# A change to a kernel

A Trainium2 kernel in Tile. Each change is traced through the code before it is run; then its result is given, and at the end why.

## The inputs

From the reference program:

~~~python
D_MODEL = 2048
BATCH = 1
SEQ = 512
DEPTH = 1
CTX_LEN = 256
GRID_W = 64
HEAD_DIM = 128
ATT_W = (3 * D_MODEL) // 4
N_Q_HEADS = ATT_W // HEAD_DIM
N_KV_HEADS = 4
Q_PER_KV = N_Q_HEADS // N_KV_HEADS
KV_W = N_KV_HEADS * HEAD_DIM
FNET_W = D_MODEL // 4
N_FNET_GROUPS = 4
FNET_GROUP = FNET_W // N_FNET_GROUPS
ROPE_THETA = 10000.0
ROPE_AXIS_DIM = HEAD_DIM // 2
ROPE_NFREQ = ROPE_AXIS_DIM // 2
Q_BLOCK = 128
EPS = 1e-6
OFF_Q = 0
OFF_K = OFF_Q + ATT_W
OFF_V = OFF_K + KV_W
OFF_ZA = OFF_V + KV_W
OFF_UB = OFF_ZA + ATT_W
OFF_ZB = OFF_UB + FNET_W
OFF_GA = OFF_ZB + FNET_W
OFF_GB = OFF_GA + D_MODEL
IN_W = OFF_GB + D_MODEL
R_ZA = 0
R_UB = OFF_UB - OFF_ZA
R_ZB = OFF_ZB - OFF_ZA
R_GA = OFF_GA - OFF_ZA
R_GB = OFF_GB - OFF_ZA
kernel_name = "hybrid_gqa_fnet_gated_dit_block"
_drawn_inputs = setup_inputs
def setup_inputs(seed: int = 0) -> dict:
    key = jax.random.key(seed)
    ks = jax.random.split(key, 16)
    f32 = jnp.float32
    nrm = lambda k, shape, s: jax.random.normal(k, shape, f32) * s
    return {
        "x": nrm(ks[0], (BATCH, SEQ, D_MODEL), 1.0),
        "c": nrm(ks[1], (BATCH, D_MODEL), 1.0),
        "ctx": nrm(ks[2], (BATCH, CTX_LEN, D_MODEL), 1.0),
        "c_ctx": nrm(ks[3], (D_MODEL,), 1.0),
        "w_ada": nrm(ks[4], (DEPTH, D_MODEL, 3 * D_MODEL), D_MODEL ** -0.5),
        "b_ada": nrm(ks[5], (DEPTH, 3 * D_MODEL), 0.01),
        "norm_g": 1.0 + nrm(ks[6], (DEPTH, D_MODEL), 0.01),
        "w_in": nrm(ks[7], (DEPTH, D_MODEL, IN_W), D_MODEL ** -0.5),
        "q_norm_g": 1.0 + nrm(ks[8], (DEPTH, HEAD_DIM), 0.01),
        "k_norm_g": 1.0 + nrm(ks[9], (DEPTH, HEAD_DIM), 0.01),
        "w_proj_a": nrm(ks[10], (DEPTH, ATT_W, D_MODEL), ATT_W ** -0.5),
        "w_proj_b": nrm(ks[11], (DEPTH, FNET_W, D_MODEL), FNET_W ** -0.5),
        "w_out": nrm(ks[12], (DEPTH, D_MODEL, D_MODEL), D_MODEL ** -0.5),
        "final_g": 1.0 + nrm(ks[13], (D_MODEL,), 0.01),
    }
def setup_inputs(seed=0):
    import zlib
    import numpy as np
    out = dict(_drawn_inputs(seed))
    spreads = {}
    factors = {'ctx': 5.043,
     'b_ada': 8.0,
     'norm_g': 8.0,
     'q_norm_g': 8.0,
     'k_norm_g': 8.0,
     'final_g': 5.567}
    for name, (base, spread) in spreads.items():
        noise = np.random.default_rng([zlib.crc32(name.encode()), seed]).standard_normal(out[name].shape)
        drawn = base * np.exp(spread * noise) if base else spread * noise
        out[name] = __import__('jax').numpy.asarray(drawn.astype(out[name].dtype))
    for name, factor in factors.items():
        out[name] = (out[name] * factor).astype(out[name].dtype)
    return out
~~~

## The kernel

This version passes the check below. Parts that the changes do not touch are left out, as marked.

~~~python
from contextlib import ExitStack
import numpy as np
import concourse.bass as bass
import concourse.tile as tile
from concourse import mybir
from concourse._compat import with_exitstack
from concourse.masks import make_identity
F32 = mybir.dt.float32
F32R = mybir.dt.float32r
ACT = mybir.ActivationFunctionType
ALU = mybir.AluOpType
AX = mybir.AxisListType
PSUM = bass.MemoryType.PSUM
DRAM = bass.MemoryType.DRAM
P = 128
D = 2048
T = 512
C = 256
KK = D // P
HD = 128
NH = 12
NKV = 4
GQ = NH // NKV
NKEY = T + C
KT = NKEY // P
EPS = 1e-6
GRID = 64
THETA = 10000.0
O_Q, O_K, O_V, O_ZA, O_UB, O_ZB, O_GA, O_GB, IN_W = 0, 1536, 2048, 2560, 4096, 4608, 5120, 7168, 9216
START = [O_UB + P * i for i in range(4)] + [O_ZB + P * i for i in range(4)]
NS = len(START)
GROUPS = [(0, 1), (1, 1), (2, 2), (4, 4), (8, 4), (12, 4)]
RAW = 4
HL, MORE_HL = 3, 2
FORMS = ("Z5", "S2", "S3", "S4")
CHAIN = ((0, 0), (0, 1), (1, 1), (1, 0))
PRODUCTS = (("P1", "A11", 0, "a"), ("Q5", "Z5", 1, "b"), ("P2", "A12", ((1, 0),), "a"), ("Q6", "S2", 2, "b"),
            ("P7", "S3", ((0, 0),), "c"), ("Q3", "S4", ((1, 1),), "b"), ("Q4", "A22", 3, "c"))
ONE_GROUP = ("P1", "Q5", "P2", "Q6", "P7", "Q3", "Q4")
OUT_GROUP = ("P1", "P2", "Q5", "Q6", "P7", "Q3", "Q4")
BY_DVE_GATES, BY_DVE_OUT = (1,), ()
KINDS = ("qz", "qz", "qz", "gate", "gate", "kv", "gate", "gate")
NQZ, KV = 3, 5
LAST = len(KINDS) - 1
CTX_FORMS = ("A11", "Z5", "A12", "A22", "S3", "S2", "S4")
def context_piece(g, name, pc):
    n = 28 * (g - NQZ) + 4 * ONE_GROUP.index(name) + pc
    if n % 2 == 0 and 0 <= n < 8:
        return "cn", n // 2
    if n % 10 == 4 and 14 <= n < 54:
        return "cr", n // 10 - 1
CHUNKS = (0, 2, 1, 3)
P7_BY_DMA = (9,)
MORE_RAWS = {"Q5": 1, "P2": 2}
BRANCH_A, BRANCH_B = (0, 1, 2, 3, 4, 5), (6, 7)
def between(g, name, pc):
    f, ready = {"P1": ("Z5", True), "Q5": ("S3", True), "P2": ("S2", pc > 1), "Q6": ("S4", False),
                "P7": ("S4", True)}.get(name, (None, True))
    return [(f, pc % 2, ready)] if f and g == 0 and (pc > 1 or name == "P2") else []
XCH = [(0, 2), (2, 2), (4, 4), (8, 4), (12, 2), (14, 2)]
def start_pieces():
    off, r = 0, []
    for kb, nk in GROUPS:
        per = 8 // nk
        new = [(kb, nk, t, min(per, NS - t)) for t in range(0, NS, per)]
        if kb == 0:
            new = [(0, 1, 0, 2), (0, 1, 2, 6)]
        for p in new:
            cols = p[1] * p[3] * P
            r.append((off, cols) + p)
            off += cols * P
    return r
@with_exitstack
def block_kernel(ctx, tc, xT, ctx_rows, ctx_toks, x, c_row, w_ss, w_gate, vecs, qkg, rope, dft_c, dft_s,
                 w_start, w_g, w_pab, w_o, final_g, out):
    nc = tc.nc
    sb = lambda name, bufs=1, side="left": ctx.enter_context(tc.tile_pool(name=name, bufs=bufs, side=side))
    def region(name, side="left", **kw):
        st = ExitStack()
        return st, st.enter_context(tc.tile_pool(name=name, bufs=1, side=side, **kw))
    const = sb("const")
    hm = sb("hm", KK)
    wp = sb("wp")
    fm = ctx.enter_context(tc.tile_pool(name="fm", bufs=1, reuse_waits="tile"))
    whole = {}
    for n, f in enumerate(("S3", "Z5")):
        for h in range(2):
            whole[f, h] = fm.tile([P, 4, 256], F32, tag=f"s{2 * n + h}", bufs=1, name=f"{f}{h}")
    dsc = ctx.enter_context(tc.tile_pool(name="dsc", bufs=1, space=DRAM))
    gs = dsc.tile([KK, P], F32, name="gs")
    k_d = dsc.tile([KT, P, 4 * P], F32, name="k_d")
    cf_d = dsc.tile([4, P, 7, 2, P], F32, name="cf_d")
    v_d = dsc.tile([NKV, P, KT, HD], F32, name="v_d")
    q_d = dsc.tile([NQZ, 4, P, 4 * P], F32, name="q_d")
    z_d = dsc.tile([NH, P, 4, HD], F32, name="z_d")
    b_d = dsc.tile([2, P, 2, T], F32, name="b_d")
    g_d = dsc.tile([2, 2, 4, P, 1024], F32, name="g_d")
    pss, ps = region("ps", None, space=PSUM)
    cnt = [0]
    def uid(s):
        cnt[0] += 1
        return f"{s}{cnt[0]}"
    turns = {}
    def slot(pool, shape, dt=F32):
        n = turns[pool] = turns.get(pool, -1) + 1
        return pool.tile([P] + list(shape), dt, tag=f"s{n % KK}", bufs=1, name=uid("s"))
    def hm_tile(shape, dt, name):
        return slot(hm, shape[1:], dt)
    def bank(shape=(P, 512)):
        return ps.tile(list(shape), F32, tag="b1", bufs=4, name=uid("pb"))
    def bank2():
        return ps.tile([P, 512], F32, tag="b2", bufs=2, name=uid("pd"))
    def bank3():
        return ps.tile([P, 512], F32, tag="b3", bufs=2, name=uid("pc"))
    def split_from(src, hi, lo):
        nc.scalar.activation(hi, src, ACT.Copy)
        return nc.vector.tensor_tensor(lo, src, hi.bitcast(F32), op=ALU.subtract)
    todo, ahead, added = [], [], []
    chain, left = [], [0] * 4
    raw_pools, hl_pools = [(wp, RAW, "raw", RAW)], [wp] * HL
    class Piece:
        def __init__(self, key, parts, cols, n, kind="wp", stage=None, pc=0, nxt=None, dst=None, off=False, plus=None):
            self.key, self.parts, self.cols, self.n, self.kind = key, parts, cols, n, kind
            self.stage, self.pc, self.nxt, self.dst = stage, pc, nxt, dst
            self.raws, self.out, self.aside, self.off, self.plus = [], None, False, off, plus
    def stream(key, src, *a, **k):
        todo.append(Piece(key, src if isinstance(src, list) else [src], *a, **k))
    def start_load():
        e = todo[0]
        if callable(e):
            if e():
                todo.pop(0)
                return True
            return False
        used = [p for a in ahead for p, _ in a.raws]
        free = [p for p in raw_pools for _ in range(p[1] - used.count(p))]
        if len(e.parts) > len(free) or e.stage == 0 and (not chain or left[e.pc]):
            return False
        todo.pop(0)
        for p, src in zip(free, e.parts):
            raw = p[0].tile([P, 1024], F32, tag=p[2], bufs=p[3], name=uid("wr"))[:, : e.cols]
            if callable(src):
                src(raw)
            else:
                nc.sync.dma_start(raw if len(src.shape) == 2 else raw.rearrange("p (i j c) -> p i j c", i=4, j=2), src)
            e.raws.append((p, raw))
        if e.plus is not None:
            nc.gpsimd.dma_start(raw, e.plus, accum_op=ALU.add)
        if e.stage == 0:
            nc.sync.dma_start(chain[e.pc], e.first)
            left[e.pc] = 1
        ahead.append(e)
        return True
    def load_turned(dst, src, g):
        for c in range(4):
            n = P * g + 32 * c
            blocks = src[:, :, n : n + 32].rearrange("t (a i) j -> i (t a) j", a=4)
            nc.sync.dma_start(dst[32 * c : 32 * c + 32].rearrange("i (u j) -> i u j", j=32), blocks)
    def load_more():
        while todo and len(ahead) < 8 + len(added) and start_load():
            pass
    class Halves:
        def __init__(self, parts):
            self.parts = parts
        def __getitem__(self, i):
            return self.parts[i[1]]
    def int_tiles(n):
        return [Halves([pairs[2 * n + k][i][:, :, 256:] for k in range(2)]) for i in range(2)]
    def hl_tiles():
        hl_pools.append(hl_pools.pop(0))
        pool = hl_pools[-1]
        if isinstance(pool, tuple):
            return [slot_tile(p, (1024,), F32R) for p in pool]
        if isinstance(pool, int):
            return int_tiles(pool)
        return [pool.tile([P, 1024], F32R, tag=t, bufs=hl_pools.count(pool), name=uid("w" + t)) for t in ("hi", "lo")]
    last_split = [None]
    def split_piece(e):
        if e.out is not None or e.kind == "raw":
            return
        raws = [r for _, r in e.raws]
        src = raws.pop(0) if e.stage is None else chain[e.pc]
        for r in raws:
            nc.vector.tensor_tensor(src, src, r, op=ALU.add)
        if e.off:
            nc.vector.tensor_tensor(src, chain[e.pc], src, op=ALU.subtract)
        hi, lo = e.dst() if e.dst else hl_tiles()
        if isinstance(hi, Halves):
            for k in range(2):
                split_from(src[:, 512 * k : 512 * k + 512].rearrange("p (a c) -> p a c", a=2), hi.parts[k], lo.parts[k])
        else:
            hi, lo = hi[:, : e.cols], lo[:, : e.cols]
            last_split[0] = split_from(src, hi, lo)
        if e.nxt is not None:
            nc.gpsimd.dma_start(chain[e.pc], e.nxt, accum_op=ALU.add)
        if e.stage == 3:
            left[e.pc] = 0
        r = lambda t: t if isinstance(t, Halves) else t.rearrange("p (n m) -> p n m", n=e.n)
        e.out = (r(hi), r(lo))
    def get(key):
        load_more()
        turn = [e for e in ahead if not e.aside]
        assert turn[0].key == key, (turn[0].key, key)
        for n, e in enumerate(turn[: len(hl_pools)]):
            if e.off and n > 2:
                break
            split_piece(e)
        load_more()
        e = turn[0]
        ahead.remove(e)
        free.extend(p[0::2] for p, _ in e.raws if p in retired)
        return e.raws[0][1] if e.kind == "raw" else e.out
    def get_aside(key):
        while not any(e.key == key for e in ahead):
            assert start_load(), key
        e = next(e for e in ahead if e.key == key)
        ahead.remove(e)
        return e.raws[0][1]
    free, retired, home = [], [], {}
    def slot_tile(p, shape, dt):
        return p[0].tile([P] + list(shape), dt, tag=p[1], bufs=1, name=uid("s"))
    def take(shape, dt=F32, pool=None):
        p = next((p for p in free if p[0] is pool), free[0])
        free.remove(p)
        t = slot_tile(p, shape, dt)
        home[id(t)] = p, t
        return t
    def give(*ts):
        free.extend(home.pop(id(t))[0] for t in ts)
    def mm3(o, ah, al, bh, bl, start, stop, cont=False):
        nc.tensor.matmul(o, ah, bh, start=start, stop=False, skip_group_check=cont)
        nc.tensor.matmul(o, ah, bl, start=False, stop=False, skip_group_check=cont)
        nc.tensor.matmul(o, al, bh, start=False, stop=stop, skip_group_check=cont)
    ident = const.tile([P, P], F32, name="ident")
    make_identity(nc, ident)
    ones = const.tile([P, P], F32, name="ones")
    nc.vector.memset(ones, 1.0)
    mhalf = const.tile([P, 16], F32, name="mhalf")
    nc.vector.memset(mhalf, -0.5)
    eps_t = const.tile([P, 1], F32, name="eps_t")
    nc.vector.memset(eps_t, EPS)
    small = const.tile([P, 6 * KK], F32, name="small")
    nc.sync.dma_start(small, vecs)
    cvt, bada, ng = small[:, : 2 * KK], small[:, 2 * KK : 5 * KK], small[:, 5 * KK :]
    bsc1 = const.tile([P, KK], F32, name="bsc1")
    nc.vector.tensor_scalar(bsc1, bada[:, KK : 2 * KK], 1.0, None, op0=ALU.add)
    shift = const.tile([P, KK, 2], F32, name="shift")
    gain = const.tile([P, KK, 2], F32, name="gain")
    gcol = const.tile([P, KK], F32, name="gcol")
    gparts = const.tile([P, 2 * KK], F32, name="gparts")
# ... lines 251 to 260 left out
    def tiles(key):
        new = [take((1024,), F32R) for _ in range(2)]
        kept.setdefault(key, []).extend(new)
        return new
    def stream_product(name, g, w, by_dve):
        what = next(p[2] for p in PRODUCTS if p[0] == name)
        for pc in range(4):
            key = (name, g, pc)
            part = lambda i: w[CHAIN[i][0], CHAIN[i][1], pc]
            if name == "P7" and g in P7_BY_DMA:
                stream(key, [part(1)], 1024, 2, pc=pc, plus=part(2))
            elif isinstance(what, tuple):
                off = name == "P7"
                stream(key, [w[a, b, pc] for a, b in what], 1024, 2, pc=pc, nxt=part(3) if off else None, off=off)
            else:
                stream(key, [part(what)] if what in by_dve else [], 1024, 2, stage=what, pc=pc,
                       nxt=part(what + 1) if what < (3 if g in P7_BY_DMA else 2) and what + 1 not in by_dve else None)
                todo[-1].first = part(0)
    flat = lambda v: v.rearrange("p t c -> p (t c)")
    def stream_keys(g):
        stream(("K", g), lambda w: load_turned(w, k_d, g), NKEY, 1, dst=lambda: tiles(g))
        stream(("V", g), flat(v_d[g]), NKEY, KT, dst=lambda: tiles(g))
    which_ctx = [0]
    def ctx_tiles():
        which_ctx[0] ^= 1
        return int_tiles(which_ctx[0])
    DONE = {"P2": (0, 0), "P7": (1, 1), "Q3": (0, 1), "Q4": (1, 0)}
    for g in range(LAST + 1):
        for name in ONE_GROUP:
# ... lines 290 to 295 left out
            for pc in range(4):
                p = context_piece(g, name, pc)
                if p:
                    src, cols = (ctx_toks[p[1]], 1024) if p[0] == "cn" else (ctx_rows[p[1]], 4 * C)
                    stream(p, src, cols, 1, "raw")
                    todo.insert(len(todo) - 4 + pc, todo.pop())
    for i in range(2):
        stream(("b", i), flat(b_d[i]), 1024, 2, dst=lambda: tiles("b"))
    for n, j in enumerate(CHUNKS):
        for pc in BRANCH_B:
            stream(("pab", j, pc), w_pab[j, pc], 1024, 2)
        if n + 1 < NKV:
            stream_keys(n + 1)
    S = {}
    for n, j in enumerate(CHUNKS):
        for pc in BRANCH_A:
            stream(("pab", j, pc), w_pab[j, pc], 1024, 2)
# ... lines 313 to 317 left out
    for name in ONE_GROUP:
        stream_product(name, 9, w_o[0], BY_DVE_OUT)
        for when, (half, c) in {"P2": [(1, (0, 0))], "P7": [(0, (0, 1)), (1, (1, 1))], "Q3": [(0, (1, 0))]}.get(name, ()):
            stream(("x", half, c), flat(x[half, c]), 1024, 1, "raw")
            if not when:
                todo.insert(len(todo) - 5, todo.pop())
    pst, ppool = region("part", "right")
    part = ppool.tile([P, NS, T], F32, name="part")
    pt = lambda i: part[:, i, :]
    pa, pap = region("pa", "right")
    xt = pap.tile([P, KK, T], F32, name="xt")
    def wada_load(kb, h):
        w = pap.tile([P, 8, 256], F32, tag="wada", bufs=4, name=uid("wa"))
        (nc.gpsimd if kb > 1 else nc.sync).dma_start(w, w_ss[kb, :, 8 * h : 8 * h + 8, :])
        return w
    for a, n in XCH:
        nc.sync.dma_start(xt[:, a : a + n, :], xT[:, a : a + n, :])
    c2 = pap.tile([P, KK, 32], F32, name="c2")
    nc.vector.memset(c2, 0.0)
    rt = pap.tile([P, 1], F32, name="rt")
    ce = pap.tile([P, 2 * KK], F32, name="ce")
    nc.scalar.activation(ce, cvt, ACT.Exp, scale=-1.0)
    nc.scalar.activation(rt, ce[:, 0:1], ACT.Sqrt)
    nc.vector.tensor_scalar(ce, ce, 1.0, None, op0=ALU.add)
    nc.vector.reciprocal(ce, ce)
    nc.vector.tensor_tensor(c2[:, :, 0:2].rearrange("p k j -> p j k"),
                            cvt.rearrange("p (j k) -> p j k", j=2),
                            ce.rearrange("p (j k) -> p j k", j=2), op=ALU.mult)
    def token_norms():
        t = hm_tile([P, 2, T], F32, name=uid("nm"))
        pick, r = t[:, 0, :].rearrange("p (t c) -> p t c", t=4), t[:, 1, :P]
        nc.gpsimd.memset(pick, 0.0)
        for t in range(4):
            nc.gpsimd.memset(pick[32 * t : 32 * t + 1, t, :], 1.0)
        acc = bank2()
        for q in range(0, KK, 2):
            two = hm_tile([P, 2, T], F32, name=uid("sq"))
            a, b = two[:, 0, :], two[:, 1, :]
            nc.scalar.activation(a, xt[:, q, :], ACT.Square)
            if q in (4, 8, 10):
                nc.vector.tensor_tensor(b, xt[:, q + 1, :], xt[:, q + 1, :], op=ALU.mult)
            else:
                nc.scalar.activation(b, xt[:, q + 1, :], ACT.Square)
            nc.vector.tensor_tensor(a, a, b, op=ALU.add)
            nc.tensor.matmul(acc, ones, a, start=q == 0, stop=q == KK - 2)
        for t in range(4):
            k = slice(32 * t, 32 * t + 32)
            nc.scalar.activation(r[k], acc[k, t * P : t * P + P], ACT.Sqrt, bias=eps_t[k, 0:1], scale=1.0 / D)
        nc.vector.reciprocal(r, r)
        return pick, r
    def spread(pick, r):
        acc = bank3()
        for t in range(4):
            nc.tensor.matmul(acc[:, t * P : t * P + P], pick[:, t, :], r, start=True, stop=True)
        return acc
    wada = {(0, h): wada_load(0, h) for h in range(2)}
    while todo and len(ahead) < 3:
        start_load()
    wada.update({(1, h): wada_load(1, h) for h in range(2)})
    def make_h(hi, lo, src, rr, kb, j):
        tmp = src
        first = nc.vector.scalar_tensor_tensor(tmp, src, gain[:, kb, j : j + 1], rr, op0=ALU.mult, op1=ALU.mult)
        nc.scalar.activation(hi, tmp, ACT.Identity, bias=shift[:, kb, j : j + 1])
        second = nc.vector.scalar_tensor_tensor(lo, tmp, shift[:, kb, j : j + 1], hi.bitcast(F32),
                                                op0=ALU.add, op1=ALU.subtract)
        return first, second
    def matvec(acc, pieces):
        kk = 0
        for w in pieces:
            for k in range(w.shape[1]):
                j = kk % 4
                nc.tensor.matmul(acc[32 * j : 32 * j + 32, :256], c2[:, kk, :], w[:, k, :],
                                 start=kk < 4, stop=kk >= KK - 4)
                kk += 1
    def columns(acc, kb):
        o = pap.tile([P, 256], F32, tag="ada_o", bufs=2, name=uid("ado"))
        nc.scalar.copy(o, acc[:, :256])
        sp = acc[:, 256:]
        for i in range(2):
            turned = nc.tensor.transpose(sp[:, P * i : P * i + P], o[:, P * i : P * i + P], ident)
        if kb == 0:
            with tc.issue_after(turned.ins):
                rx0.append(spread(*norms))
            warm(3, o)
        r = pap.tile([P, 2, 2], F32, tag="ada_r", bufs=2, name=uid("adr"))
        nc.vector.tensor_reduce(r, sp.rearrange("p (h g r) -> p h r g", h=2, g=4)[:, :, 0:2, :], axis=AX.X, op=ALU.add)
        return r
    def warm(n, src):
        for _ in range(n):
            nc.tensor.matmul(wacc[:, :256], ones, src, start=True, stop=True)
    def start_work():
        def keep(dst, acc, first):
            if first:
                nc.scalar.copy(dst, acc)
            else:
                nc.vector.tensor_tensor(dst, acc, dst, op=ALU.add)
        sums_u = [bank() for _ in range(4)]
        for p in start_pieces():
            kb, nk, t, nt = p[2:]
            if (kb, t) == (KK - 4, 4):
                yield 0
            wh, wl = get(("start", p))
            for i in range(nt):
                whole_sum = t + i < 4
                acc = sums_u[t + i] if whole_sum else bank3()
                c = slice(P * i, P * i + P)
                for k in range(nk):
                    mm3(acc, wh[:, k, c], wl[:, k, c], hhi[kb + k], hlo[kb + k],
                        k == 0 and not (whole_sum and kb), k == nk - 1, cont=whole_sum and kb > 0)
                if not whole_sum or kb + nk == KK:
                    keep(pt(t + i), acc, kb == 0 or whole_sum)
                yield 3 * nk
    def modulation(kb):
        acc = bank2()
        matvec(acc, [wada.pop((kb, h), None) or wada_load(kb, h) for h in range(2)])
        sp = columns(acc, kb)
        nc.vector.tensor_scalar(shift[:, kb, :], sp[:, 0, :], bada[:, kb : kb + 1], None, op0=ALU.add)
        nc.vector.tensor_scalar(gain[:, kb, :], sp[:, 1, :], bsc1[:, kb : kb + 1], ng[:, kb : kb + 1],
                                op0=ALU.add, op1=ALU.mult)
    wacc = bank3()
    rx = pap.tile([P, T], F32, name="rx")
    rx0 = []
    norms = token_norms()
    modulation(0)
    def form_row(j):
        a, b = xt[:, j, :], xt[:, j + 8, :]
        h, i = divmod(j, 4)
        d = pap.tile([P, 1], F32, tag="d", bufs=2, name=uid("d"))
        nc.vector.tensor_tensor(d, shift[:, j, 0:1], shift[:, j + 8, 0:1], op=ALU.subtract)
        nc.vector.tensor_tensor(whole["S3", h][:, i, :], a[:, :256], a[:, 256:], op=ALU.subtract)
        nc.vector.scalar_tensor_tensor(whole["Z5", h][:, i, :], a[:, 256:], d, b[:, 256:], op0=ALU.add, op1=ALU.subtract)
    work = start_work()
    done = 0
    for kb in range(KK):
        if kb:
            modulation(kb)
        if kb % 2 == 0:
            pairs.append([hm_tile([P, 2, T], F32R, name=uid(n)) for n in ("hh", "hl")])
        hhi[kb], hlo[kb] = (t[:, kb % 2, :] for t in pairs[-1])
        ins = make_h(hhi[kb], hlo[kb], xt[:, kb, :], rx if kb else rx0[0], kb, 0)
        if kb >= 8:
            form_row(kb - 8)
        if kb == 0:
            nc.scalar.copy(rx, rx0[0])
            split_piece(ahead[0])
            with tc.issue_after(ins[1].ins):
                for e in ahead[1:3]:
                    split_piece(e)
        full = max([k + n for k, n in GROUPS if k + n <= kb] or [0])
        owed = 24 * full
        lim = min(owed, done + 32)
        while done < lim:
            done += next(work)
    while next(work):
        pass
    pa.close()
    rp = ctx.enter_context(tc.tile_pool(name="rp", bufs=1, reuse_waits="tile"))
    chain += [rp.tile([P, 1024], F32, name=f"R{pc}") for pc in range(4)]
    raw_pools += [(rp, 1, f"raw{i}", 1) for i in range(2)]
    fn, fnp = region("fn")
    uh = fnp.tile([P, 4, T], F32R, name="uh")
    ul = fnp.tile([P, 4, T], F32R, name="ul")
    fch = fnp.tile([P, 2, 256], F32R, name="fch")
    fsq = fnp.tile([P, 2, 2, 2, T], F32R, name="fsq")
    def halves(g):
        u2 = fnp.tile([P, T], F32, tag="u2", bufs=2, name=uid("u2"))
        nc.vector.tensor_tensor(u2[:, :256], part[:, g, :256], part[:, g, 256:], op=ALU.add)
        nc.vector.tensor_tensor(u2[:, 256:], part[:, g, :256], part[:, g, 256:], op=ALU.subtract)
        split_from(u2, uh[:, g, :], ul[:, g, :])
# ... lines 487 to 494 left out
    AH = {}
    def channels(g):
        ah = fnp.tile([P, 4, 256], F32R, tag="ah", bufs=2, name=uid("ah"))
        al = fnp.tile([P, 4, 256], F32R, tag="al", bufs=2, name=uid("al"))
        for m2 in range(2):
            acc = bank()
            for i in range(2):
                mt = 2 * m2 + i
                s = slice(mt * P, (mt + 1) * P)
                mm3(acc[:, 256 * i : 256 * i + 256], uh[:, g, s], ul[:, g, s], fch[:, 0, :], fch[:, 1, :], True, True)
            split_from(acc.rearrange("p (i n) -> p i n", i=2), ah[:, 2 * m2 : 2 * m2 + 2, :], al[:, 2 * m2 : 2 * m2 + 2, :])
        AH[g] = ah, al
    def positions(g):
        ah, al = AH.pop(g)
        acc = bank()
        for e in range(2):
            o = acc[:, 256 * e : 256 * e + 256]
            n = slice(256 * e, 256 * e + 256)
            for a in range(2):
                c = slice(128 * a, 128 * a + 128)
                for r in range(2):
                    mm3(o, ah[:, 2 * e + r, c], al[:, 2 * e + r, c], fsq[:, 0, a, r, n], fsq[:, 1, a, r, n],
                        a == 0 and r == 0, a == 1 and r == 1)
        alt = lambda v: v.rearrange("p (s e) -> p e s", e=2)
        nc.vector.scalar_tensor_tensor(alt(part[:, 4 + g, :]), acc.rearrange("p (e s) -> p e s", e=2), 1.0 / 256.0,
                                       alt(part[:, 4 + g, :]), op0=ALU.mult, op1=ALU.mult)
    def gate_b(g):
        z = part[:, 4 + g, :]
        e = fnp.tile([P, T], F32, tag="sil", bufs=1, name=uid("e"))
        nc.scalar.activation(e, z, ACT.Sigmoid)
        nc.vector.tensor_tensor(z, z, e, op=ALU.mult)
# ... lines 526 to 533 left out
    for i in range(2):
        nc.gpsimd.dma_start(b_d[i], part[:, 4 + 2 * i : 6 + 2 * i, :])
    pst.close()
    pss.close()
    fm2 = ctx.enter_context(tc.tile_pool(name="fm2", bufs=1, reuse_waits="tile"))
# ... lines 539 to 542 left out
    new_ev = lambda n=3: evp.tile([P, 2, 512], F32, tag=f"ev{n}", bufs=1, name=uid("ev"))
    qzs, qzp = region("qzp", "right", reuse_waits="tile")
    psp = ctx.enter_context(tc.tile_pool(name="psp", bufs=1, space=PSUM, reuse_waits="tile"))
    last_y = [0]
    rows4 = lambda hi, lo: [(hi[:, j, :], lo[:, j, :]) for j in range(4)]
    def make_form(f, h):
        whole[f, h] = src = whole.pop(("S3" if f == "S2" else "S2", h))
        if (f, h) == ("S4", 1):
            whole[f, h] = new_ev().rearrange("p t (j c) -> p (t j) c", j=2)
        c = slice(256, 512) if f == "S2" else slice(0, 256)
        for i in range(2):
            rows = slice(2 * i, 2 * i + 2)
            a, b = (v[:, :, c].bitcast(F32) for v in pairs[4 + 2 * h + i])
            o, v = whole[f, h][:, rows, :], src[:, rows, :]
            nc.vector.tensor_tensor(o, a, v, op=ALU.add if f == "S2" else ALU.subtract)
            nc.vector.tensor_tensor(o, o, b, op=ALU.add)
    def split_form(src):
        pair_of = []
        for _ in range(2):
            i = turn_fm[0] % KK if turn_fm[0] < KK else (2, 3, 0, 1)[turn_fm[0] % 4]
            turn_fm[0] += 1
            pair_of.append(slot_tile((fms[i], f"s{i}"), (4, 256), F32R))
        hi, lo = pair_of
        split_from(src, hi, lo)
        return rows4(hi, lo)
    def pair(tag, skip=0):
        if tag == "y":
            last_y[0] += 1 + skip
            return psp.tile([P, 2, 512], F32, tag=f"y{last_y[0] % 2}", bufs=1, name=uid(tag))
        return psp.tile([P, 2, 512], F32, tag=tag, bufs=2, name=uid(tag))
# ... lines 573 to 576 left out
    def job():
        if late:
            late.pop(0)()
        if jobs:
            jobs.pop(0)()
    class Banks:
        def __init__(self, tag="x"):
            self.b = [pair(tag) for _ in range(2)]
        def __getitem__(self, i):
            return self.b[i[1]][i[0], 0, i[2]]
    class Group:
        def __init__(self, g, forms, new, done, tags, last=None):
            self.g, self.forms, self.new, self.done, self.tags, self.last = g, forms, new, done, tags, last
            self.acc, self.V, self.more = {}, None, None
        def mm(self, a, form, j, t, w, start, stop, cont=False):
            s = slice(t * P, (t + 1) * P)
            ah, al = self.forms[form][j]
            mm3(a[:, t, :], ah[:, s], al[:, s], w[0][:, j % 2, :], w[1][:, j % 2, :],
                start, stop, cont)
        def run(self, name):
            form, which = next((f, c) for n, f, _, c in PRODUCTS if n == name)
            start = which not in self.acc
            if start:
                self.acc[which] = Banks(self.tags[which]) if (self.g, which) in ((8, "b"), (9, "c")) else pair(self.tags[which])
            a = self.acc[which]
            if name == "Q4" and self.last:
                return self.finish(a, form)
            if self.more:
                self.more.begin(name)
            for pc in range(4):
                w = get((name, self.g, pc))
                order = [(k, t) for k in range(2) for t in range(2)]
                if self.g == 8 and (name, pc) in (("Q5", 3), ("Q6", 0)):
                    order = [(k, t) for t in range(2) for k in range(2)]
                for k, t in order:
                    self.mm(a, form, 2 * pc + k, t, w, start and pc == 0 and k == 0,
                            pc == 3 and k == 1, cont=not start)
                if self.more:
                    self.more.products(name, which, pc, w, start)
# ... lines 616 to 625 left out
            def sub(o, x, y):
                for t in by if a in (x, y) else [slice(None)]:
                    nc.vector.tensor_tensor(o[:, t], x[:, t, :], y[:, t, :], op=ALU.subtract)
            if name == "P1":
                self.X = self.new(0)
                nc.scalar.copy(self.X, a)
            elif name == "Q5":
                self.Y = self.new(1)
                for t in by:
                    nc.scalar.copy(self.Y[:, t], a[:, t, :])
            elif name == "P2":
                self.done(0, 0, a, None)
            elif name == "Q6":
                self.V = self.new(2)
                sub(self.V, a, self.X)
                sub(self.Y, self.V, self.Y)
            elif name == "P7" and self.last:
                sub(self.V, self.V, a)
                self.done(1, 1, self.V, self.V)
            elif name == "P7":
                sub(self.V, self.V, a)
                self.done(1, 1, self.V, self.V)
            elif name == "Q3":
                if not self.last:
                    sub(self.X, a, self.X)
                self.done(0, 1, a if self.last else self.X, self.X)
            elif name == "Q4":
                sub(self.Y, a, self.Y)
                self.done(1, 0, self.Y, self.Y)
            if self.more:
                self.more.end(name, which)
        def finish(self, a, form):
            w = []
            for t in range(2):
                for j in range(8):
                    if len(w) <= j // 2:
                        w.append(get(("Q4", self.g, j // 2)))
                        job()
                        job()
                    self.mm(a, form, j, t, w[j // 2], False, j == 7, cont=True)
                self.last(self.Y, a, t)
    def gate_done(half, c, v, t):
        t = new_ev(2) if t is None else t
        g = KINDS[: group.g].count("gate")
        nc.scalar.activation(t, v, ACT.Sigmoid)
        nc.scalar.dma_start(g_d[g // 2, half, 2 * (g % 2) + c], t.rearrange("p t c -> p (t c)"))
    for f in FORMS:
        forms[f] = [None] * 8
    qr = qzp.tile([P, 2048], F32, name="qr")
    new_q = lambda: qr[:, :1024].rearrange("p (a h d) -> p a h d", a=2, h=4)
    turning = qr[:, 1024:].rearrange("p (a t d) -> p a t d", a=2, t=4)
    def load_rotations(rows):
        nc.scalar.dma_start(turning, rope)
        nc.scalar.dma_start(new_q()[:, 0, 0:2, :], rows)
    def rotations(factor):
        r, gq = turning, new_q()[:, 0, 0:2, :]
        for a in range(2):
            nc.vector.scalar_tensor_tensor(r[:, a], r[:, a], factor,
                                           gq[:, None, a, :].broadcast_to([P, 4, HD]), op0=ALU.mult, op1=ALU.mult)
    sums, stats = small[:, :32], gain.rearrange("p k j -> p (k j)")
    def root_of(ss, n=HD):
        nc.gpsimd.tensor_scalar(ss, ss, 1.0 / n, EPS, op0=ALU.mult, op1=ALU.add)
        nc.gpsimd.tensor_tensor(ss, ss, mhalf[:, : ss.shape[-1]], op=ALU.pow)
    qss = [small[:, 32:48], small[:, 48:64], small[:, 80:96]]
    def rotated(half, v, t2, ss, scaled, store):
        v = v.rearrange("p t (h d) -> p t h d", h=4)
        r, shape = new_q(), lambda w: w.rearrange("p t (h d) -> p t h d", h=4)
        r5 = lambda w: w.rearrange("p h (a f j) -> p h a f j", a=2, f=2)
        box = []
        def squares(b):
            if not b:
                box.append(shape(t2()))
            for h in range(4):
                nc.scalar.activation(box[0][:, b, h, :], v[:, b, h, :], ACT.Square,
                                     accum_out=ss[:, 4 * b + h : 4 * b + h + 1])
        def turn_by(b):
            cosb, sinb = (turning[:, i, 2 * half + b, None, :].broadcast_to([P, 4, HD]) for i in range(2))
            nc.vector.tensor_tensor(r[:, b], v[:, b], cosb, op=ALU.mult)
            for f in range(2):
                nc.vector.tensor_tensor(r5(box[0][:, b])[:, :, :, f, :], r5(v[:, b])[:, :, :, 1 - f, :],
                                        r5(sinb)[:, :, :, f, :], op=ALU.mult)
        def join():
            root_of(ss)
            nc.vector.tensor_tensor(box[0], r, box[0], op=ALU.add)
            if scaled:
                nc.vector.tensor_tensor(box[0], box[0],
                                        ss.rearrange("p (t h) -> p t h", t=2)[:, :, :, None].broadcast_to([P, 2, 4, HD]),
                                        op=ALU.mult)
        def end():
            nc.vector.transpose(r.rearrange("p t h d -> p (t h d)"), box[0].rearrange("p t h d -> p (t h d)"))
            for b in range(2):
                store(2 * half + b, r[:, b])
        def first(b):
            squares(b)
            turn_by(b)
# ... lines 721 to 726 left out
    def qz_done(half, c, v, t):
        if c:
            e = pair("x" if half else "y")
            nc.scalar.activation(e, v, ACT.Tanh, scale=0.5)
            nc.vector.scalar_tensor_tensor(v, e, 1.0, v, op0=ALU.add, op1=ALU.mult)
            r = v.rearrange("p t (h d) -> p t h d", h=4)
            for b in range(2):
                nc.scalar.dma_start(z_d[4 * group.g : 4 * group.g + 4, :, 2 * half + b, :].rearrange("h p d -> p h d"), r[:, b])
        else:
            to = q_d[group.g]
            rotated(half, v, lambda: pair("y"), qss[group.g][:, 8 * half : 8 * half + 8], False,
                    lambda t, r: nc.scalar.dma_start(to[t].rearrange("p (h d) -> p h d", h=4), r))
    by_group = lambda v: v.rearrange("g p d -> p g d")
    def kv_done(half, c, v, t):
        if c:
            r = v.rearrange("p t (g d) -> p t g d", g=4)
            for b in range(2):
                nc.scalar.dma_start(by_group(v_d[:, :, 2 * half + b, :]), r[:, b])
        else:
            rotated(half, v, lambda: pair("y", 1) if half else pair("x"), sums[:, 8 * half : 8 * half + 8], True,
                    lambda t, r: nc.scalar.dma_start(k_d[t].rearrange("p (h d) -> p h d", h=4), r))
    class Context:
        def __init__(self):
            self.acc, self.e = pair("y"), flat(new_ev())
            self.X, self.Y = self.e[:, :512], self.e[:, 512:]
            t = rp.tile([P, 1024], F32, tag="raw1", bufs=1, name="cxe")
            self.V, self.K = t[:, :512], t[:, 512:]
        def begin(self, name):
            self.f = get(("cf", name))
            if name == "Q5":
                nc.sync.dma_start(self.K.rearrange("p (h d) -> p h d", h=4), qkg[:, 2:3, :].broadcast_to([P, 4, HD]))
        def products(self, name, which, pc, w, start):
            a = self.acc[:, 1 if which == "b" else 0, :]
            for k in range(2):
                j = 2 * pc + k
                fh, fl = (f.parts[j // 4][:, j % 4 // 2, P * (j % 2) : P * (j % 2) + P] for f in self.f)
                mm3(a, fh, fl, w[0][:, k, :], w[1][:, k, :], start and pc == 0 and k == 0, pc == 3 and k == 1,
                    cont=not start)
# ... lines 765 to 785 left out
        def values(self, b, v):
            nc.scalar.dma_start(by_group(v_d[:, :, 4 + b, :]), v.rearrange("p (g d) -> p g d", g=4))
        def keys(self, b, v):
            ss = sums[:, 16 + 4 * b : 20 + 4 * b]
            for h in range(4):
                s = slice(P * h, P * h + P)
                nc.scalar.activation(self.V[:, s], v[:, s], ACT.Square, accum_out=ss[:, h : h + 1])
            root_of(ss)
            nc.vector.tensor_tensor(self.V, v, self.K, op=ALU.mult)
            by_head = lambda w: w.rearrange("p (h d) -> p h d", h=4)
            nc.vector.tensor_tensor(by_head(v), by_head(self.V), ss[:, :, None].broadcast_to([P, 4, HD]), op=ALU.mult)
            nc.vector.transpose(self.V, v)
            nc.scalar.dma_start(k_d[4 + b], self.V)
    cparts = qr[:, :1792].rearrange("p (f j c) -> p f j c", f=7, j=2)
    crs, diag = qr[:, 1792:], qr[:, :256].rearrange("p (b c) -> p b c", b=2)
    def context_squares(i, raw):
        nc.scalar.activation(raw, raw, ACT.Square, accum_out=sums[:, i : i + 1])
    def context_norm():
        ss = sums[:, 4:6]
        nc.vector.tensor_tensor(ss, sums[:, 0:4:2], sums[:, 1:4:2], op=ALU.add)
        root_of(ss, D)
        for b in range(2):
            nc.vector.tensor_scalar(diag[:, b, :], ident, ss[:, b : b + 1], None, op0=ALU.mult)
    def context_spread():
        acc = pair("y")[:, 0, :C]
        for b in range(2):
            nc.tensor.matmul(acc[:, b * P : b * P + P], ones, diag[:, b, :], start=True, stop=True)
        nc.scalar.copy(crs, acc)
    def context_row(i, raw):
        t, raw = cparts, raw.rearrange("p (b s c) -> p b s c", b=4, s=2)
        a11, a21, a12, a22, s3, s2, s4 = (t[:, f] for f in range(7))
# ... lines 817 to 821 left out
        nc.vector.tensor_tensor(s3, a11, a21, op=ALU.subtract)
# ... lines 823 to 834 left out
    def load_row(half):
        row = crow[half] = take((1024,)) if half else rp.tile([P, 1024], F32, tag="raw1", bufs=1, name=uid("crow"))
        nc.gpsimd.dma_start(row, c_row[:, 1024 * half : 1024 * half + 1024].broadcast_to([P, 1024]))
    def silu_of_row(half):
        e, row = take((1024,)), crow[half]
        nc.scalar.activation(e, row, ACT.Tanh, scale=0.5)
        nc.vector.scalar_tensor_tensor(row, e, 1.0, row, op0=ALU.add, op1=ALU.mult)
        give(e)
    def ask_gate(q):
        todo.insert(0, Piece(("gate", q), [w_gate[q]], 1024, 1, "raw"))
        todo[0].aside = True
    def use_gate(q):
        w = get_aside(("gate", q))
        with tc.issue_after(last_split[0].ins):
            nc.vector.scalar_tensor_tensor(w, w, 0.5, crow[q // KK], op0=ALU.mult, op1=ALU.mult,
                                           accum_out=gparts[:, q : q + 1])
    qz, qs, kv = {}, {}, {}
    def load_head(h):
        qz[h] = take((2, T))
        nc.gpsimd.dma_start(qz[h][:, 1, :], flat(z_d[h]))
        load_turned(qz[h][:, 0, :], q_d[h // 4], h % 4)
    def get_keys(g):
        keys = get(("K", g))
        kv[g] = tuple(w[:, 0, :] for w in keys) + get(("V", g))
    def split_queries(h):
        qs[h] = take((2, T), F32R)
        split_from(qz[h][:, 0, :], qs[h][:, 0, :], qs[h][:, 1, :])
# ... lines 862 to 936 left out
    def fill(n):
        for _ in range(n):
            next(fl, None)
    probs, pts, branch = {}, {}, {}
    NSTEP = 4 * NH
# ... lines 942 to 957 left out
    def divide(i):
        h, t = divmod(i, 4)
        z = qz[h][:, 1, t * P : t * P + P]
        r = stats[:, 4 * (i % 4) + 2 : 4 * (i % 4) + 3]
        nc.vector.reciprocal(r, stats[:, 4 * (i % 4) + 1 : 4 * (i % 4) + 2])
        nc.vector.tensor_scalar(z, z, r, None, op0=ALU.mult)
    def turn(i):
        p = probs.pop(i)
        tp = flat(psp.tile([P, 2, 512], F32, tag=f"y{turned_y}", bufs=1, name=uid("tp")))
        for k in range(KT):
            nc.tensor.transpose(tp[:, k * P : (k + 1) * P], p[:, k * P : (k + 1) * P], ident)
        if i % 2 == 0:
            pts[i // 2] = [atp.tile([P, KT, 256], F32R, tag=n, bufs=2, name=uid(n)) for n in ("pth", "ptl")]
        c = slice((i % 2) * P, (i % 2) * P + P)
        split_from(tp[:, :NKEY].rearrange("p (k q) -> p k q", k=KT), *(w[:, :, c] for w in pts[i // 2]))
        give(p)
# ... lines 974 to 996 left out
    def products(j, accs):
        for pc in BRANCH_A:
            wh, wl = get(("pab", j, pc))
            sh, sl = S[pc]
            for t in range(4):
                s = slice(t * P, (t + 1) * P)
                for k in range(2):
                    mm3(accs[t // 2][:, t % 2, :], sh[:, k, s], sl[:, k, s], wh[:, k, :], wl[:, k, :],
                        pc == 0 and k == 0, pc == BRANCH_A[-1] and k == 1)
                yield pc, t
# ... lines 1007 to 1041 left out
    gp = ctx.enter_context(tc.tile_pool(name="gp", bufs=1, side="right", reuse_waits="tile"))
    free += [(gp, f"s{i}") for i in range(6)]
    def load_gate(which, half, j):
        t = take((2, 512), pool=gp)
        nc.gpsimd.dma_start(t, g_d[which, half, j].rearrange("p (t c) -> p t c", t=2))
        return t
# ... lines 1048 to 1051 left out
    def turn_merged(j, i, tag):
        tp = pair(tag)
        for b in range(2):
            for t in range(4):
                c = slice((2 * i + b) * P, (2 * i + b + 1) * P)
                nc.tensor.transpose(tp[:, b, t * P : (t + 1) * P], merged[j, t // 2][:, t % 2, c], ident)
        if i == 0:
            raws[j] = [take((4, 256)) for _ in range(2)]
        else:
            give(*(merged[j, h] for h in range(2) if id(merged[j, h]) in home))
        for h in range(2):
            nc.scalar.copy(raws[j][h][:, 2 * i : 2 * i + 2, :], tp[:, :, 256 * h : 256 * h + 256])
# ... lines 1064 to 1084 left out
    def form_job(name, h):
        return lambda: form(name, h)
# ... lines 1087 to 1139 left out
    def load_rows(g):
        for l, src in ((gates, gs.rearrange("(o k) p -> o (k p)", o=1)), (fgs, final_g)):
            l[g] = take((2, 512))
            nc.gpsimd.dma_start(l[g], src[:, 1024 * g : 1024 * g + 1024].broadcast_to([P, 1024]))
    row = lambda l, j: l[j // 2][:, j % 2, None, :].broadcast_to([P, 2, 512])
    ssq = const.tile([P, 4, 5], F32, name="ssq")
# ... lines 1146 to 1148 left out
    def squares_of(v, t, i):
        nc.scalar.activation(squared[:, : v.shape[-1]], v, ACT.Square, accum_out=ssq[:, t, i : i + 1])
    def finish_chunk(half, j):
        t = o[half, j]
        for i in range(2):
            squares_of(t[:, i, :], 2 * half + i, j)
        nc.vector.tensor_tensor(t, t, row(fgs, j), op=ALU.mult)
    def prepare(t, half, j):
        o[half, j] = t
        nc.vector.tensor_tensor(t, t, row(gates, j), op=ALU.mult)
        nc.vector.tensor_tensor(t, get_x(half, j), t, op=ALU.subtract)
# ... lines 1160 to 1177 left out
    def get_x(half, j):
        return get(("x", half, j)).rearrange("p (t c) -> p t c", t=2)
    def rms(t):
        r = const.tile([P, 2], F32, tag="r", bufs=4, name=uid("r"))
        nc.vector.tensor_reduce(r[:, 0:1], ssq[:, t, :], axis=AX.X, op=ALU.add)
        nc.scalar.activation(r[:, 1:2], r[:, 0:1], ACT.Sqrt, bias=eps_t[:, 0:1], scale=1.0 / D)
        nc.vector.reciprocal(r[:, 1:2], r[:, 1:2])
        return r[:, 1:2]
    def store(t, j, q=None):
        (q or nc.sync).dma_start(out[t * P : (t + 1) * P, 512 * j : 512 * j + 512], o[t // 2, j][:, t % 2, :])
    def scale_early(t):
        r = rms(t)
        for j in (2, 3, 0, 1):
            v = o[0, j][:, t, :]
            if j == 1:
                nc.vector.scalar_tensor_tensor(v, v, r, fgs[0][:, 1, :], op0=ALU.mult, op1=ALU.mult)
            elif j == 2:
                nc.vector.tensor_scalar(v, v, r, None, op0=ALU.mult)
            else:
                nc.scalar.mul(v, v, r)
            store(t, j)
    class Rms:
        def __init__(self, t):
            self.t, self.r = t, const.tile([P, 2], F32, tag="r", bufs=4, name=uid("r"))
        def add(self):
            nc.vector.tensor_reduce(self.r[:, 0:1], ssq[:, self.t, :], axis=AX.X, op=ALU.add)
        def root(self):
            nc.scalar.activation(self.r[:, 1:2], self.r[:, 0:1], ACT.Sqrt, bias=eps_t[:, 0:1], scale=1.0 / D)
        def turn(self):
            nc.vector.reciprocal(self.r[:, 1:2], self.r[:, 1:2])
        def scale(self, j, act=False, q=None):
            v, r = o[1, j][:, self.t - 2, :], self.r[:, 1:2]
            if j == 0:
                nc.vector.scalar_tensor_tensor(v, v, r, fgs[0][:, 0, :], op0=ALU.mult, op1=ALU.mult)
            elif act:
                nc.scalar.mul(v, v, r)
            else:
                nc.vector.tensor_scalar(v, v, r, None, op0=ALU.mult)
            store(self.t, j, q)
# ... lines 1217 to 1221 left out
        def weigh(c):
            nc.vector.tensor_tensor(tmp[:, c], a[:, t, c], gates[0][:, 0, c], op=ALU.mult)
        def add(c, i):
            nc.vector.tensor_tensor(Y[:, t, c], tmp[:, c], Y[:, t, c], op=ALU.add)
            squares_of(Y[:, t, c], 2 + t, i)
# ... lines 1227 to 1251 left out
    def free_form(name):
        for h in range(2):
            give(*held.pop((name, h)))
# ... lines 1255 to 1259 left out
    def more_raws(n):
        for _ in range(n):
            p = free.pop(0)
            added.append(p[:1] + (1,) + p[1:] + (1,))
        raw_pools.extend(added[-n:])
# ... lines 1265 to 1295 left out
def _layout(x, c, ctx, c_ctx, w_ada, b_ada, norm_g, w_in, q_norm_g, k_norm_g, w_proj_a, w_proj_b, w_out, final_g):
    A = lambda v: np.ascontiguousarray(v)
# ... lines 1298 to 1314 left out
    rows = np.stack([g[0], sw(g[0]), g[1], sw(g[1])])
# ... lines 1316 to 1322 left out
    def chunks(w):
        w = w.reshape(8, 2, P, -1, 512).transpose(3, 0, 2, 1, 4)
        return w.reshape(w.shape[0], 8, P, 1024)
# ... lines 1326 to 1333 left out
def kernel(**inputs):
    import concourse.bacc as bacc
    from concourse.bass_utils import run_bass_kernel_spmd
    arrays = _layout(**inputs)
    nc = bacc.Bacc("TRN2", target_bir_lowering=False, num_devices=1, dynamic_dma_scratch_size=4096)
    aps = {k: nc.dram_tensor(f"in_{k}", v.shape, mybir.dt.from_np(v.dtype), kind="ExternalInput").ap()
           for k, v in arrays.items()}
    out = nc.dram_tensor("out_y", (T, D), F32, kind="ExternalOutput").ap()
    with tile.TileContext(nc) as tc:
        block_kernel(tc, **aps, out=out)
    r = run_bass_kernel_spmd(nc, [{f"in_{k}": v for k, v in arrays.items()}], core_ids=[0])
    return r.results[0]["out_y"].reshape(1, T, D)
~~~

## The check

Each version is built for the chip and then run in the instruction-level simulator with its race detector on. The run must end, and the outputs must be finite and agree with the reference within bounds. A version can fail by a data race, a semaphore race, a deadlock, NaN or inf, wrong values, a read of memory that it has not written, or a refusal by the build. The simulator fills memory that was never written with NaN and refuses most reads of bytes that still belong to an earlier tile. Tile gives a tile its slot at its first write; tiles of one tag take their slots in the order in which the code first writes them, while other ready work may be reordered; a deadlock over slots is found when the kernel is built. The race detector takes semaphore waits and drains, with what follows from them, as order. Queue order serves between TensorE's matmuls and transposes, except in the row-tile case below; on another engine it does not order a compute instruction's write after an earlier compute instruction's read, whatever the distance. It also counts as data races, when nothing orders them, two engines on one PSUM bank and 32-partition quadrant, reads included; two matmuls from different row tiles of one tiling mode into one bank and quadrant; and two Pool instructions in which different Q7 cores both read or both write the same 16 partitions, the cores being counted from each operand's start partition. A wait on an engine's compute instruction covers its earlier compute instructions. Most reads of SBUF or PSUM bytes last written under another tensor's name are refused, padding included.

## Change 1, to the kernel above

~~~diff
--- before.py
+++ after.py
@@ -29,7 +29,7 @@
 O_Q, O_K, O_V, O_ZA, O_UB, O_ZB, O_GA, O_GB, IN_W = 0, 1536, 2048, 2560, 4096, 4608, 5120, 7168, 9216
 START = [O_UB + P * i for i in range(4)] + [O_ZB + P * i for i in range(4)]
 NS = len(START)
-GROUPS = [(0, 1), (1, 1), (2, 2), (4, 4), (8, 4), (12, 4)]
+GROUPS = [(0, 1), (1, 1), (2, 1), (3, 1), (4, 2), (6, 2), (8, 4), (12, 4)]
 RAW = 4
 HL, MORE_HL = 3, 2
 FORMS = ("Z5", "S2", "S3", "S4")
@@ -57,12 +57,14 @@
     f, ready = {"P1": ("Z5", True), "Q5": ("S3", True), "P2": ("S2", pc > 1), "Q6": ("S4", False),
                 "P7": ("S4", True)}.get(name, (None, True))
     return [(f, pc % 2, ready)] if f and g == 0 and (pc > 1 or name == "P2") else []
+ROOMS = {2: ("s1", "s2", "s3", "s4"), **{kb: ("s5", "s6", "s7", "s8") for kb in (3, 6, 9)}}
 XCH = [(0, 2), (2, 2), (4, 4), (8, 4), (12, 2), (14, 2)]
 def start_pieces():
     off, r = 0, []
     for kb, nk in GROUPS:
-        per = 8 // nk
-        new = [(kb, nk, t, min(per, NS - t)) for t in range(0, NS, per)]
+        new = [(kb, nk, t, 8 // nk) for t in range(0, NS, 8 // nk)]
+        if nk == 4:
+            new[:2] = [(kb, 2, 0, 4), (kb + 2, 2, 0, 4)]
         if kb == 0:
             new = [(0, 1, 0, 2), (0, 1, 2, 6)]
         for p in new:
@@ -327,9 +329,18 @@
     pa, pap = region("pa", "right")
     xt = pap.tile([P, KK, T], F32, name="xt")
     def wada_load(kb, h):
-        w = pap.tile([P, 8, 256], F32, tag="wada", bufs=4, name=uid("wa"))
-        (nc.gpsimd if kb > 1 else nc.sync).dma_start(w, w_ss[kb, :, 8 * h : 8 * h + 8, :])
+        q = nc.gpsimd if kb > 5 else nc.sync
+        if kb in ROOMS:
+            w = hm.tile([P, 4, 256], F32, tag=ROOMS[kb][h], bufs=1, name=uid("wq"))
+            q.dma_start(w, w_ss[kb, :, 4 * h : 4 * h + 4, :])
+        else:
+            w = pap.tile([P, 8, 256], F32, tag="wada", bufs=4, name=uid("wa"))
+            q.dma_start(w, w_ss[kb, :, 8 * h : 8 * h + 8, :])
         return w
+    def wada_loads(kb):
+        for h in range(4 if kb in ROOMS else 2):
+            if (kb, h) not in wada:
+                wada[kb, h] = wada_load(kb, h)
     for a, n in XCH:
         nc.sync.dma_start(xt[:, a : a + n, :], xT[:, a : a + n, :])
     c2 = pap.tile([P, KK, 32], F32, name="c2")
@@ -371,9 +382,10 @@
             nc.tensor.matmul(acc[:, t * P : t * P + P], pick[:, t, :], r, start=True, stop=True)
         return acc
     wada = {(0, h): wada_load(0, h) for h in range(2)}
-    while todo and len(ahead) < 3:
+    while len(ahead) < 2:
         start_load()
-    wada.update({(1, h): wada_load(1, h) for h in range(2)})
+    wada_loads(1)
+    start_load()
     def make_h(hi, lo, src, rr, kb, j):
         tmp = src
         first = nc.vector.scalar_tensor_tensor(tmp, src, gain[:, kb, j : j + 1], rr, op0=ALU.mult, op1=ALU.mult)
@@ -381,14 +393,13 @@
         second = nc.vector.scalar_tensor_tensor(lo, tmp, shift[:, kb, j : j + 1], hi.bitcast(F32),
                                                 op0=ALU.add, op1=ALU.subtract)
         return first, second
-    def matvec(acc, pieces):
-        kk = 0
-        for w in pieces:
-            for k in range(w.shape[1]):
-                j = kk % 4
-                nc.tensor.matmul(acc[32 * j : 32 * j + 32, :256], c2[:, kk, :], w[:, k, :],
-                                 start=kk < 4, stop=kk >= KK - 4)
-                kk += 1
+    def matvec(acc, pieces, kb):
+        rows = [w[:, k, :] for w in pieces for k in range(w.shape[1])]
+        order = list(range(KK)) if kb < 2 else list(range(KK))[::-1]
+        for n, kk in enumerate(order):
+            j = kk % 4
+            nc.tensor.matmul(acc[32 * j : 32 * j + 32, :256], c2[:, kk, :], rows[kk],
+                             start=n < 4, stop=n >= KK - 4)
     def columns(acc, kb):
         o = pap.tile([P, 256], F32, tag="ada_o", bufs=2, name=uid("ado"))
         nc.scalar.copy(o, acc[:, :256])
@@ -429,7 +440,8 @@
                 yield 3 * nk
     def modulation(kb):
         acc = bank2()
-        matvec(acc, [wada.pop((kb, h), None) or wada_load(kb, h) for h in range(2)])
+        wada_loads(kb)
+        matvec(acc, [wada[kb, h] for h in range(4) if (kb, h) in wada], kb)
         sp = columns(acc, kb)
         nc.vector.tensor_scalar(shift[:, kb, :], sp[:, 0, :], bada[:, kb : kb + 1], None, op0=ALU.add)
         nc.vector.tensor_scalar(gain[:, kb, :], sp[:, 1, :], bsc1[:, kb : kb + 1], ng[:, kb : kb + 1],
@@ -438,6 +450,9 @@
     rx = pap.tile([P, T], F32, name="rx")
     rx0 = []
     norms = token_norms()
+    wada_loads(2)
+    start_load()
+    wada_loads(3)
     modulation(0)
     def form_row(j):
         a, b = xt[:, j, :], xt[:, j + 8, :]
@@ -463,11 +478,17 @@
             with tc.issue_after(ins[1].ins):
                 for e in ahead[1:3]:
                     split_piece(e)
-        full = max([k + n for k, n in GROUPS if k + n <= kb] or [0])
-        owed = 24 * full
-        lim = min(owed, done + 32)
+        owed = 0
+        for p in start_pieces():
+            if p[2] + p[3] > kb:
+                break
+            owed += 3 * p[3] * p[5]
+        lim = min(owed, done + (32 if kb < 12 else 24))
         while done < lim:
             done += next(work)
+            if kb == 1 and (4, 0) not in wada:
+                wada_loads(4)
+                wada_loads(5)
     while next(work):
         pass
     pa.close()
~~~

### Trace

1. The hunks, in order.
 - `GROUPS` becomes eight groups: (0,1),(1,1),(2,1),(3,1),(4,2),(6,2),(8,4),(12,4).
 - `ROOMS` names tags of pool `hm`: s1..s4 for kb 2, s5..s8 for kb 3, 6 and 9. In `start_pieces`, a group of four has its first two pieces replaced by two half-depth pieces.
 - `wada_load` takes four [P,4,256] tiles from `hm` for kb in ROOMS, and otherwise two [P,8,256] tiles of tag `wada`. The queue is sync up to kb 5, then gpsimd. `wada_loads` is new.
 - The preload is two pieces, then wada 1, then a third piece.
 - `matvec` collects rows and reverses the order for kb >= 2; `modulation` calls `wada_loads`.
 - After `token_norms()`: wada 2, a fourth piece, wada 3.
 - The main loop counts `owed` per piece, and at kb 1 loads wada 4 and 5.

2. Coverage of the pieces. kb 0 gives (0,1,0,2),(0,1,2,6). Groups of one at kb 1, 2, 3 give one piece with t=0, nt=8. Groups of two give t=0 and t=4 with nt=4. The group at 8 starts as t=0,2,4,6 with nt=2; `new[:2]` becomes (8,2,0,4),(10,2,0,4), leaving (8,4,4,2),(8,4,6,2). Columns t 0..3 get depths 8..11 and columns 4..7 get 8..11: each once. Group 12 is alike. Every piece apart from the two of kb 0 has `p[1] * p[3] * P` = 1024 columns, the raw tile's width. The count is 2+1+1+1+2+2+4+4 = 17, and the old list gave 2+1+2+4+4+4 = 17, so the rotation of `hl_pools` and the total offset are the same. The packing in `_layout` and the streaming of start pieces are left out, so whether they take the tuples as given is not visible.

3. Does accumulation into `sums_u` survive the half-depth pieces? For t+i < 4, start is `k == 0 and not (whole_sum and kb)`: true only at kb 0. Each of the four sums has its own `b1` bank (bufs=4), and later matmuls pass start=False with `cont`. The PSUM page says a matmul without the first flag adds where the bit is set, and no other group enters those banks. `kb + nk == KK` holds for (14,2,0,4) only, where each sum is copied out once. At (12,2,0,4) it is 14, so nothing is copied early. For columns 4..7 `keep` copies at kb 0 and adds afterwards. No partial sum is lost or doubled.

4. Can the `yield 0` be swallowed inside the main loop? It comes before piece (12,4,4,2). With p = (off, cols, kb, nk, t, nt), `owed` adds 3·nk·nt, matching the yields of `3 * nk` for each i. At kb 1: pieces (0,..) give 6+18 = 24, then (1,1,0,8) ends at 2 and breaks. At kb 10: everything through group 6, plus (8,2,0,4); then (10,2) ends at 12 and breaks. At kb 15: (12,2,0,4) ends at 14 and counts, (14,2,0,4) ends at 16 and breaks. So `lim` never reaches the yields of (14,2,0,4), let alone the zero. `while next(work)` then runs the backlog and those four yields, and stops at the zero. The two pieces left for later are the same columns 4..7 of group 12 as before.

5. Are `hhi` and `hlo` present for each piece run? A piece runs only when its kb+nk <= current kb, and the loop has filled 0..kb by then. After the loop all sixteen exist.

6. Slots of `hm`. `token_norms` takes s0 for `pick` and `r`, then eight `two` tiles on turns 1..8: s1..s8. The pairs then take s9,s10 (kb 0), s11,s12 (kb 2), s13,s14 (kb 4), s15,s0 (kb 6), s1,s2 (kb 8), s3,s4 (kb 10), s5,s6 (kb 12), s7,s8 (kb 14). This assumes no earlier `hm` tile in the omitted lines. Tag s1 sees: `two`, wada (2,0), pair of kb 8. Tag s5 sees: `two`, wada 3, wada 6, wada 9, pair of kb 12. Each older tile's last reader is written in code before the next tile's first write: modulation(2) before kb 8, modulation(3) before wada 6, modulation(6) before wada 9, modulation(9) before kb 12. Tag s0 is last read by `spread` in modulation(0), before kb 6. Sizes are 4·256·4 = 4096 bytes against 2·512·4 = 4096, so the pool does not grow.

7. Does the direct `hm.tile` call disturb the counter `turns`? It does not go through `slot`, so the pairs keep the tags they had, and later `pairs` users index tiles, not tags.

8. Tag `wada`, bufs=4: kb 0 and 1 fill four slots; 4 and 5 follow at kb 1. The loads stand after `done += next(work)`, and modulation(1) has already been written, so all four slots have their readers. kb 7, 8, 10 and on then load inside their own modulation. `(kb, h) not in wada` keeps a loaded tile from loading twice, and the dictionary is no longer popped, so `for h in range(4) if (kb, h) in wada` yields two tiles of 8 or four of 4: 16 rows either way. For kb in ROOMS the sources `4 * h : 4 * h + 4` for h 0..3 cover those 16 rows.

9. Could the sync queue block itself? Its code order is `small`, xT, wada 0, two pieces, wada 1, a third piece, wada 2 (waiting on norm tiles s1..s4), a fourth piece, wada 3 (s5..s8). The norms need xT, `ones` and engine work, none of which is fed by a later sync entry. At kb 1, wada 4 and 5 wait for modulation(0) and (1), whose weights were issued earlier. Raw slots: four pieces with one part each, and RAW = 4, so `start_load` finds room each time; `while len(ahead) < 2` ends after two calls. No wait points forward. The gpsimd loads from kb 6 wait likewise on earlier matvecs.

10. Reversed `matvec`: for kb >= 2, n = 0..3 gives kk 15..12, j = 3,2,1,0: each quadrant gets its first flag once. n = 12..15 gives kk 3..0 and the stops. The zero region on the PSUM page is bank × written quadrant, so one quadrant's start does not clear another's bits. `c2[:, kk, :]` still meets `rows[kk]`. The contraction spans all 128 partitions, so there are no different row tiles. Values differ only by summation order.

11. Splits at kb 0: `ahead` now holds four, and `ahead[1:3]` still means pieces two and three; three split pairs fit HL = 3. The fourth is split at a later `get`. The keys come in the order of `start_pieces`, which the assertion in `get` requires. Banks `b3`: spread, `warm`, then the column sums, in unchanged order.

12. Is any new read unwritten? Each wada tile is wholly written by its own load under its own name before its matvec reads it; Tile orders the DMA after the previous tile's readers. `wada` and `hm` exist before the first call of `wada_loads`. DMA queues used are sync and gpsimd to SBUF, plain copies, legal on both.

13. Weighing: no fault was found. The riskiest new access is wada 9 in s5..s8 just ahead of the pairs of kb 12 and 14; it is closed by `wada_loads(kb)` standing in modulation(9), with its matvec written before those pairs. The remaining doubt is the omitted packing of `w_start`, which the existing special case at kb 0 suggests follows the piece list. The forecast is a pass.

Verdict before the run: it passes the check (chance of passing: 86 in 100).

### Result

The version passed the check. It also gave the right result on a Trainium2 chip.

## Why change 1 passed

A near version read memory that it had not written, or went out of bounds:

~~~text
RuntimeError: Attempt to read data for sbuf tensor part_106 (id: 20) accessed memory that's uninitialized
~~~

From that version to this one:

~~~diff
--- before.py
+++ after.py
@@ -30,5 +30,5 @@
 START = [O_UB + P * i for i in range(4)] + [O_ZB + P * i for i in range(4)]
 NS = len(START)
-GROUPS = [(0, 1), (1, 1), (2, 1), (3, 1), (4, 2), (6, 2), (8, 4), (12, 2), (14, 2)]
+GROUPS = [(0, 1), (1, 1), (2, 1), (3, 1), (4, 2), (6, 2), (8, 4), (12, 4)]
 RAW = 4
 HL, MORE_HL = 3, 2
~~~

The fragile place is the marker in `start_work`: `if (kb, t) == (KK - 4, 4): yield 0`. `while next(work): pass` stops there, and `halves` then reads `part[:, g, :256]`. The four whole sums reach `part` only when `kb + nk == KK`, so that piece must precede the marker. This rule comes from the code.

With `(12, 4)`, `new[:2] = [(kb, 2, 0, 4), (kb + 2, 2, 0, 4)]` gives (12,2,0,4), (14,2,0,4), (12,4,4,2), (12,4,6,2). Both whole-sum pieces come first; (14,2,0,4) copies the sums, then the marker stops the loop. The remaining two pieces only add to columns 4 to 7, which kb 0 had already written.

In the near version `(12, 2), (14, 2)` gives (12,2,0,4), (12,2,4,4), (14,2,0,4), (14,2,4,4), because the reordering applies only to `nk == 4`. The marker comes before (12,2,4,4). By hand count the main loop ends with `done` at 312, so the first `next(work)` returns 0 and (14,2,0,4) is left for later. Columns 0 to 3 of `part` are then unwritten. The message names `part_106` as uninitialized; the reading line is likely the `tensor_tensor` in `halves`, since the message names no instruction.

The trace in hindsight. The forecast was right. Steps 3 and 4 decided it together: the copy falls in (14,2,0,4), and its four yields precede the zero. Step 4 is false in "runs the backlog and those four yields": by the hand count `done` reaches 312 at kb 15, equal to `owed`, so no backlog remains. Step 3's "holds for (14,2,0,4) only" is true among the whole-sum pieces alone: (12,4,4,2) and (12,4,6,2) meet `kb + nk == KK` too, but they hold columns 4 to 7, so the argument about the sums stands. Step 13 named wada 9 as the riskiest access; the near run shows the marker's place in the piece order to be a real one. Steps 2 and 13 rested on the left-out packing of `w_start`, and step 6 on no earlier `hm` tile in left-out lines; the passing run settles the packing and shows no harm from the other.

To carry over. When a list of work pieces is regrouped and a generator pauses at a marker keyed to one piece, check that every piece whose result is read after the pause and before the generator runs on comes before that marker in the new order.
